# A change to a kernel

A Trainium2 kernel in Tile. Each change is traced through the code before it is run; then its result is given, and at the end why.

## The inputs

From the reference program:

~~~python
D_MODEL = 1024
BATCH = 1
SEQ = 256
DEPTH = 4
N_MIXERS = 3
BLOCK = 128
N_BUCKETS = 32
MAX_DISTANCE = 128
N_BIAS_CH = 16
DA_HEADS = 8
DA_QK_DIM = 64
DA_V_DIM = 2 * DA_QK_DIM
SB_HEADS = 16
SB_DIM = D_MODEL // SB_HEADS
SW_Q_HEADS = 16
SW_KV_HEADS = 4
SW_DIM = 64
SW_WINDOW = 128
D_FF = 2752
CONV_W = 3
EPS = 1e-6
NEG = -1e30
N_A = (DEPTH + 2) // 3
N_B = (DEPTH + 1) // 3
N_C = DEPTH // 3
DEPTH_2 = 1
D_MIX = D_MODEL
N_ATTN_HEADS = 8
ATTN_HEAD_DIM = 64
D_ATTN = N_ATTN_HEADS * ATTN_HEAD_DIM
D_POOL = D_MIX - D_ATTN
POOL_WINDOWS = (2, 4, 8, 16)
N_POOL_GROUPS = len(POOL_WINDOWS)
POOL_GROUP_DIM = D_POOL // N_POOL_GROUPS
D_IN = 3 * D_ATTN + D_POOL
MOBA_BLOCK = 256
MOBA_TOPK = 3
Q_CHUNK = 32
N_MEM = 256
XA_HEADS = 4
XA_HEAD_DIM = D_MODEL // XA_HEADS
D_FF_2 = 2816
MACARON_WEIGHT = 0.5
RMS_EPS = 1e-6
_drawn_inputs = setup_inputs
def setup_inputs(seed=0):
    out = dict(first_inputs(seed))
    for name, value in second_inputs(seed + 1).items():
        if name != "x":
            out[name + "_2"] = value
    return out
def setup_inputs(seed=0):
    import zlib
    import numpy as np
    out = dict(_drawn_inputs(seed))
    spreads = {}
    factors = {'sw_sinks': 4.658}
    for name, (base, spread) in spreads.items():
        noise = np.random.default_rng([zlib.crc32(name.encode()), seed]).standard_normal(out[name].shape)
        drawn = base * np.exp(spread * noise) if base else spread * noise
        out[name] = __import__('jax').numpy.asarray(drawn.astype(out[name].dtype))
    for name, factor in factors.items():
        out[name] = (out[name] * factor).astype(out[name].dtype)
    return out
~~~

## The kernel

This version passes the check below.

~~~python
import math
from contextlib import ExitStack, contextmanager
import numpy as np
import concourse.bacc as bacc
import concourse.bass as bass
import concourse.tile as tile
from concourse import bass_utils, mybir
F32 = mybir.dt.float32
F32R = mybir.dt.float32r
AF = mybir.ActivationFunctionType
OP = mybir.AluOpType
AX = mybir.AxisListType
PSUM = bass.MemoryType.PSUM
DRAM = bass.MemoryType.DRAM
ORDER = mybir.DependencyInfo(mybir.DependencyClass.NoSync, mybir.DependencyReason.DATA)
P = 128
T = 256
D = 1024
KT = 8
DEPTH = 4
D_FF = 2752
D_FF2 = 2816
NEG = -1e30
EPS = 1e-6
N_UNITS = 564
N_CHUNKS = N_UNITS // 2
GAINS = (
    ["attn_norm%d" % i for i in range(DEPTH)] + ["ffn_norm%d" % i for i in range(DEPTH)]
    + ["final_norm", "ffn1_pre_g_2", "ffn1_post_g_2", "mix_pre_g_2", "mix_post_g_2", "xa_pre_g_2",
       "mem_g_2", "xa_post_g_2", "ffn2_pre_g_2", "ffn2_post_g_2"]
)
GAIN_COL = {n: KT * i for i, n in enumerate(GAINS)}
CONV_COL = KT * len(GAINS)
N_UP = 43
SUBLN_COL = CONV_COL + DEPTH * 4 * N_UP
PSCALE_COL = SUBLN_COL + 2
SINK_COL = PSCALE_COL + 4
N_VEC = SINK_COL + 32
SW_HEADS = []
for _p in range(2):
    for _r in range(4):
        SW_HEADS.append((8 * _p + _r, 8 * _p + 4 + _r))
def up_cols(i):
    if i < 21:
        return [np.arange(128 * i, 128 * i + 128), np.arange(D_FF + 128 * i, D_FF + 128 * i + 128)]
    a = np.arange(128 * 21, D_FF)
    return [np.concatenate([a, D_FF + a])]
def t5_bucket(dist):
    d = np.maximum(dist, 0)
    large = 16 + (np.log(np.maximum(d, 1).astype(np.float32) / 16) / math.log(8.0) * 16).astype(np.int32)
    return np.where(d < 16, d, np.minimum(large, 31))
class Act:
    def __init__(self, h, l):
        self.h, self.l, self.done = h, l, set()
class Net:
    def __init__(self, tc, ctx, A):
        self.tc = tc
        self.nc = tc.nc
        self.A = A
        self.side = []
        self.silus = []
        pool = lambda n, b, **k: ctx.enter_context(tc.tile_pool(name=n, bufs=b, **k))
        self.const = pool("const", 1)
        self.res = pool("res", 1)
        self.stage = pool("stage", 4)
        self.wsp = pool("wsp", 5)
        self.tmp = pool("tmp", 2)
        self.pu = pool("pu", 3, space=PSUM)
        self.psd = pool("psd", 5, space=PSUM)
        self.dram = pool("dram", 1, space=DRAM)
        self.rec = []
        self.pos = 0
        self.n_dma = 0
        self.n_split = 0
        self.chunks = {}
        self.wunits = {}
        self.AHEAD = 3
        self.lo_engines = "V"
        self.lo_count = 0
        self.bt_bufs = 3
    def dma_to(self, c):
        while self.n_dma <= min(c, N_CHUNKS - 1):
            i = self.n_dma
            t = self.stage.tile([P, 2048], F32, tag="stage", name="stage")
            if i == 0:
                for q in range(4):
                    self.nc.sync.dma_start(out=t[:, q * 512:q * 512 + 512], in_=self.A["w"][i, :, q * 512:q * 512 + 512])
            else:
                self.nc.sync.dma_start(out=t, in_=self.A["w"][i])
            self.chunks[i] = t
            self.n_dma += 1
    def split_to(self, u):
        nc = self.nc
        while self.n_split <= min(u, N_UNITS - 1):
            i = self.n_split
            self.dma_to(i // 2 + 3)
            src = self.chunks[i // 2][:, (i % 2) * 1024:(i % 2) * 1024 + 1024]
            hi = self.wsp.tile([P, 1024], F32R, tag="whi", name="whi")
            lo = self.wsp.tile([P, 1024], F32R, tag="wlo", name="wlo")
            e = self.lo_engines[self.lo_count % len(self.lo_engines)]
            self.lo_count += 1
            eng = nc.gpsimd if e == "P" else nc.vector
            step = 512 if i < 2 else 1024
            for o in range(0, 1024, step):
                s = slice(o, o + step)
                nc.scalar.activation(hi[:, s], src[:, s], AF.Copy)
                eng.tensor_tensor(lo[:, s], src[:, s], hi[:, s].bitcast(F32), OP.subtract)
            self.wunits[i] = (hi, lo)
            self.n_split += 1
    def take(self, n=1):
        u, o = divmod(self.pos, 8)
        assert o + n <= 8
        if o == 4:
            self.split_to(u + self.AHEAD)
            self.wunits.pop(u - 1, None)
        self.pos += n
        hi, lo = self.wunits[u]
        return hi[:, o * 128:(o + n) * 128], lo[:, o * 128:(o + n) * 128]
    def wblock(self, name, idx, rows, cols):
        self.rec.append((name, idx, rows, cols))
        return self.take(1)
    def mm(self, out, lhsT, rhs, start, stop):
        self.nc.tensor.matmul(out, lhsT, rhs, start=start, stop=stop, skip_group_check=True)
    def fm(self, specs, act, kts, first=True, last=True, rows=None):
        ah, al = act.h, act.l
        for kt in kts:
            rw = rows[kt] if rows is not None else np.arange(128 * kt, 128 * kt + 128)
            n = len(rw)
            while kt not in act.done:
                self.tick(True)
            for out, name, idx, cols, clear in specs:
                hi, lo = self.wblock(name, idx, rw, cols)
                self.mm(out, hi[:n], ah[:n, kt], first and clear and kt == kts[0], False)
                self.mm(out, hi[:n], al[:n, kt], False, False)
                self.mm(out, lo[:n], ah[:n, kt], False, last and kt == kts[-1])
                self.tick()
    def tm(self, outs, name, idx, cols, act):
        ah, al = act.h, act.l
        for kt in range(KT):
            rw = np.arange(128 * kt, 128 * kt + 128)
            self.rec.append((name, idx, rw, cols[:128]))
            self.rec.append((name, idx, rw, cols[128:]))
            hi, lo = self.take(2)
            for t in range(2):
                ts = slice(128 * t, 128 * t + 128)
                self.mm(outs[t], ah[:, kt, ts], hi, kt == 0, False)
                self.mm(outs[t], al[:, kt, ts], hi, False, False)
                self.mm(outs[t], ah[:, kt, ts], lo, False, kt == KT - 1)
            self.tick()
    def spawn(self, gen, delay=0):
        self.side.append([self.pos + delay, gen])
    def tick(self, force=False):
        for item in list(self.side):
            if item in self.side and (force or item[0] <= self.pos):
                try:
                    item[0] = self.pos + next(item[1])
                except StopIteration:
                    self.side.remove(item)
    def drain(self):
        while self.side:
            self.tick(True)
    def ubank(self):
        return self.pu.tile([P, 512], F32, tag="u", name="u")
    def sbank(self):
        return self.psd.tile([P, 512], F32, tag="s", name="s")
    def gain(self, name, j):
        c = GAIN_COL[name] + j
        return self.vec[:, c:c + 1]
    def after(self, later, earlier):
        self.tc.add_manual_dep(later, earlier.name, ORDER, reason="activation table order")
    def pin(self):
        p = self.nc.scalar.preload_act_table_set("natural_log_exp_and_others").ins
        for i in self.silus:
            self.after(p, i)
        self.silus = []
        self.pinned = p
    def exp_ln(self, out, in_, func, **kw):
        i = self.nc.scalar.activation(out, in_, func, **kw).ins
        self.after(i, self.pinned)
    def silu(self, out, in_):
        i = self.nc.scalar.activation(out, in_, AF.Silu).ins
        self.after(i, self.pinned)
        self.silus.append(i)
    def new_act(self, tag="xt", pool=None):
        pool = pool or self.res
        h = pool.tile([P, KT, T], F32R, tag=tag + "h", name=tag + "h")
        l = pool.tile([P, KT, T], F32R, tag=tag + "l", name=tag + "l")
        return Act(h, l)
    def scaled_split(self, act, j, src, gcol):
        nc = self.nc
        h, l = act.h, act.l
        act.done.add(j)
        nc.scalar.activation(h[:, j], src, AF.Copy, scale=gcol)
        nc.vector.scalar_tensor_tensor(l[:, j], src, gcol, h[:, j].bitcast(F32), op0=OP.mult, op1=OP.subtract)
    def sumsq(self, j, src, n=KT, scale=None, key="ss"):
        nc = self.nc
        kw = {} if scale is None else {"scale": scale}
        if j == 0:
            self.acc = getattr(self, "acc", {})
            self.acc[key] = self.tmp.tile([P, T], F32, tag="acc" + key, name="acc" + key, bufs=1)
            nc.scalar.activation(self.acc[key], src, AF.Square, **kw)
            return
        sq = self.tmp.tile([P, T], F32, tag="sq", name="sq")
        nc.scalar.activation(sq, src, AF.Square, **kw)
        eng = nc.vector if j >= n - 2 or self.pos == 0 else nc.gpsimd
        eng.tensor_tensor(self.acc[key], self.acc[key], sq, OP.add)
    def ones_sum(self, acc):
        ps = self.sbank()
        self.mm(ps[:, :T], self.ones, acc, True, True)
        return ps[:, :T]
    def rsqrt_of(self, out, src, scale):
        nc = self.nc
        ln = self.tmp.tile([P, T], F32, tag="ln", name="ln", bufs=1)
        self.exp_ln(ln, src, AF.Ln, scale=scale, bias=self.eps)
        self.exp_ln(out, ln, AF.Exp, scale=-0.5)
    def norm_r(self, key="ss"):
        r = self.tmp.tile([P, T], F32, tag="r", name="r")
        self.rsqrt_of(r, self.ones_sum(self.acc[key]), 1.0 / D)
        return r
    def start_norm(self, f=None, tok=False, delay=10):
        self.r = self.rq = self.rtok = None
        def gen():
            self.r = self.norm_r()
            if f is not None:
                self.rq = self.tmp.tile([P, T], F32, tag="rq", name="rq", bufs=1)
                self.nc.scalar.activation(self.rq, self.r, AF.Copy, scale=f)
            yield 4
            if tok:
                self.rtok = self.tok_r(self.r)
        self.spawn(gen(), delay)
    def tok_r(self, r):
        ps = self.sbank()
        for t in range(2):
            self.nc.tensor.transpose(ps[:, 128 * t:128 * t + 128], r[:, 128 * t:128 * t + 128], self.ident)
        rt = self.tmp.tile([P, 2], F32, tag="rtok", name="rtok")
        self.nc.vector.tensor_copy(rt, ps[:, 0:T].rearrange("p (t c) -> p t c", t=2)[:, :, 0])
        return rt
    def feed(self, act, j, g):
        self.scaled_split(act, j, self.x[:, j], self.gain(g, j))
        self.sumsq(j, self.x[:, j])
    def out_proj(self, name, idx, act, rows, evac, order=tuple(range(KT))):
        cols = [np.arange(128 * c, 128 * c + 128) for c in range(KT)]
        banks = [self.ubank(), self.ubank()]
        at = lambda c: banks[c // 2][:, (c % 2) * T:(c % 2) * T + T]
        self.fm([(at(c), name, idx, cols[c], c % 2 == 0) for c in range(4)], act, order, rows=rows)
        self.drain()
        for c in range(4):
            evac(c, at(c))
        for c in range(4, KT):
            evac(c, self.unit(name, idx, cols[c], act, rows=rows))
    def residual_evac(self, act, g):
        def evac(c, ps):
            self.nc.vector.tensor_tensor(self.x[:, c], self.x[:, c], ps, OP.add)
            self.feed(act, c, g)
        return evac
    def scores(self, pool, qT, kT, khalf, bt, init):
        nc = self.nc
        s = pool.tile([P, 2, 384], F32, tag="s", name="s")
        mx = pool.tile([P, 4], F32, tag="mx", name="mx")
        ps = [self.sbank(), self.sbank()]
        for j in range(2):
            hs = slice(64 * j, 64 * j + 64)
            self.mm(ps[j][:, 0:128], qT[hs, 0:128], kT[hs, 0:128], True, True)
            self.mm(ps[j][:, 128:384], qT[hs, 128:256], kT[hs, 0:256], True, True)
        for j in range(2):
            for t in range(2):
                sl = slice(0, 128) if t == 0 else slice(128, 384)
                bs = slice(128, 256) if t == 0 else slice(0, 256)
                nc.vector.tensor_tensor_reduce(
                    s[:, j, sl], ps[j][:, sl], bt[:, j, bs], 1.0, init(j), OP.add, OP.max,
                    mx[:, 2 * j + t:2 * j + t + 1])
        nm = pool.tile([P, 4], F32, tag="nm", name="nm")
        sm = pool.tile([P, 4], F32, tag="sm", name="sm")
        nc.vector.tensor_scalar(nm, mx, -1.0, None, op0=OP.mult)
        for j in range(2):
            for t in range(2):
                sl = slice(0, 128) if t == 0 else slice(128, 384)
                c = 2 * j + t
                self.exp_ln(s[:, j, sl], s[:, j, sl], AF.Exp, bias=nm[:, c:c + 1],
                                     accum_out=sm[:, c:c + 1])
        return s, nm, sm
    def transposed(self, pool, a, ps):
        for i, o in ((0, 0), (1, 128), (2, 256)):
            self.nc.tensor.transpose(ps[:, o:o + 128], a[:, o:o + 128], self.ident)
    def load_bias(self, pool, kind, chans):
        bt = pool.tile([P, 2, 256], F32, tag="bt", name="bt", bufs=self.bt_bufs)
        c0, c1 = chans
        if kind == "alibi":
            self.nc.sync.dma_start(out=bt, in_=self.A["alibi"][c0:c0 + 2].rearrange("h p c -> p h c"))
            return bt
        first = self.rows_d[kind, c0]
        src = bass.AP(tensor=first.tensor, offset=first.offset + 127,
                      ap=[[383, P], [384 * P * (c1 - c0), 2], [1, 256]])
        self.nc.sync.dma_start(out=bt, in_=src)
        return bt
    def split_from(self, act, j, src):
        nc = self.nc
        h, l = act.h, act.l
        act.done.add(j)
        nc.scalar.activation(h[:, j], src, AF.Copy)
        nc.vector.tensor_tensor(l[:, j], src, h[:, j].bitcast(F32), OP.subtract)
    def da_head(self, pool, oT, h, slot, q, k, vget):
        nc = self.nc
        bt = self.bts.pop(h)
        s, nm, sm = self.scores(pool, q, k, None, bt, lambda j: -3e38)
        if h + 2 < 8:
            self.bts[h + 2] = self.load_bias(pool, 0, (2 * h + 4, 2 * h + 5))
        rs = pool.tile([P, 4], F32, tag="rs", name="rs")
        nc.vector.reciprocal(rs, sm)
        nc.vector.tensor_scalar(rs[:, 2:4], rs[:, 2:4], self.nlam[:, slot:slot + 1], None, op0=OP.mult)
        a = pool.tile([P, 384], F32, tag="a", name="a")
        for t in range(2):
            sl = slice(0, 128) if t == 0 else slice(128, 384)
            nc.vector.tensor_scalar(a[:, sl], s[:, 0, sl], rs[:, t:t + 1], None, op0=OP.mult)
            nc.vector.scalar_tensor_tensor(a[:, sl], s[:, 1, sl], rs[:, 2 + t:3 + t], a[:, sl],
                                           op0=OP.mult, op1=OP.add)
        yield 14
        ps = self.sbank()
        self.transposed(pool, a, ps)
        aT = pool.tile([P, 384], F32, tag="aT", name="aT")
        nc.scalar.activation(aT, ps[:, 0:384], AF.Copy)
        yield 3
        while vget(h) is None:
            yield 1
        v, vo = vget(h)
        po = self.sbank()
        o = po[:, 0:T]
        self.mm(o, v[:, 0, vo:vo + 128], aT[:, 0:256], True, False)
        self.mm(po[:, 128:256], v[:, 1, vo:vo + 128], aT[:, 256:384], False, True)
        sq = pool.tile([P, T], F32, tag="osq", name="osq")
        nc.scalar.activation(sq, o, AF.Square)
        yield 3
        ss = self.ones_sum(sq)
        ro = pool.tile([P, T], F32, tag="ro", name="ro")
        self.rsqrt_of(ro, ss, 1.0 / 128)
        f = pool.tile([P, T], F32, tag="of", name="of")
        nc.vector.scalar_tensor_tensor(f, o, self.subln[:, slot:slot + 1], ro, op0=OP.mult, op1=OP.mult)
        self.split_from(oT, h, f)
    def sb_block(self, pool, oT, b, q, k, vget):
        nc = self.nc
        zm = pool.tile([P, 2, 384], F32, tag="s", name="zm")
        e = pool.tile([P, 2, 384], F32, tag="e", name="e")
        sp = pool.tile([P, 2, 384], F32, tag="sp", name="sp")
        sh = pool.tile([P, 2, 384], F32R, tag="sh", name="sh")
        sl = pool.tile([P, 2, 384], F32R, tag="sl", name="sl")
        for j in range(2):
            hs = slice(64 * j, 64 * j + 64)
            ps = self.sbank()
            self.mm(ps[:, 0:256], k[hs, 0:128], q[hs, 0:256], True, True)
            self.mm(ps[:, 256:384], k[hs, 128:256], q[hs, 128:256], True, True)
            nc.vector.tensor_tensor(zm[:, j], ps[:, 0:384], self.sbmask, OP.add)
            nc.scalar.activation(e[:, j], zm[:, j], AF.Abs)
            self.exp_ln(e[:, j], e[:, j], AF.Exp, scale=-1.0)
            self.exp_ln(e[:, j], e[:, j], AF.Ln, bias=1.0)
            nc.vector.scalar_tensor_tensor(sp[:, j], zm[:, j], 0.0, e[:, j], op0=OP.max, op1=OP.add)
            nc.scalar.activation(sh[:, j], sp[:, j], AF.Copy)
            nc.vector.tensor_tensor(sl[:, j], sp[:, j], sh[:, j].bitcast(F32), OP.subtract)
        yield 24
        aT = pool.tile([P, 2, 384], F32, tag="aT2", name="aT2")
        c0 = self.sbank().rearrange("p (j q) -> p j q", j=2)
        c1 = self.sbank()[:, 0:256].rearrange("p (j q) -> p j q", j=2)
        for n, t in enumerate((sh, sl)):
            self.mm(c0, self.tri_r, t[:, :, 0:256], n == 0, False)
            self.mm(c0[:, :, 128:256], self.ones_r, t[:, :, 256:384], False, n == 1)
            self.mm(c1, self.tri_r, t[:, :, 256:384], n == 0, n == 1)
        nc.vector.tensor_tensor(aT[:, :, 0:256], zm[:, :, 0:256], c0, OP.subtract)
        nc.vector.tensor_tensor(aT[:, :, 256:384], zm[:, :, 256:384], c1, OP.subtract)
        self.exp_ln(aT, aT, AF.Exp)
        yield 6
        while vget(b) is None:
            yield 1
        self.pv_pair(oT, b, aT, vget(b), (0, 1))
    def pv_pair(self, oT, b, aT, vv, heads):
        v, vo = vv
        po = self.sbank()
        for j in range(2):
            vs = slice(vo + 64 * heads[j], vo + 64 * heads[j] + 64)
            hs = slice(64 * j, 64 * j + 64)
            self.mm(po[hs, 0:256], v[:, 0, vs], aT[:, j, 0:256], True, False)
            self.mm(po[hs, 128:256], v[:, 1, vs], aT[:, j, 256:384], False, True)
        self.split_from(oT, b, po[:, 0:T])
    def sm_block(self, pool, oT, b, q, k, vget, sinks, nxt):
        nc = self.nc
        bt = self.bts.pop(b)
        if sinks is None:
            init = lambda j: -3e38
        else:
            init = lambda j: sinks[:, 2 * j:2 * j + 1]
        s, nm, sm = self.scores(pool, q, k, None, bt, init)
        nxt(b)
        if sinks is not None:
            es = pool.tile([P, 4], F32, tag="es", name="es")
            nc.vector.tensor_tensor(es, sinks, nm, OP.add)
            self.exp_ln(es, es, AF.Exp)
            nc.vector.tensor_tensor(sm, sm, es, OP.add)
        rs = pool.tile([P, 4], F32, tag="rs", name="rs")
        nc.vector.reciprocal(rs, sm)
        for j in range(2):
            for t in range(2):
                sl = slice(0, 128) if t == 0 else slice(128, 384)
                nc.vector.tensor_scalar(s[:, j, sl], s[:, j, sl], rs[:, 2 * j + t:2 * j + t + 1], None, op0=OP.mult)
        yield 24
        aT = pool.tile([P, 2, 384], F32, tag="aT2", name="aT2")
        for j in range(2):
            ps = self.sbank()
            self.transposed(pool, s[:, j], ps)
            nc.scalar.activation(aT[:, j], ps[:, 0:384], AF.Copy)
        yield 3
        while vget(b) is None:
            yield 1
        self.pv_pair(oT, b, aT, vget(b), (0, 1))
    def scaled(self, pool, ps, r, tag, bufs=4):
        t = pool.tile([P, T], F32, tag=tag, name=tag, bufs=bufs)
        self.nc.vector.tensor_tensor(t, ps, r, OP.mult)
        return t
    def v_unit(self, pool, name, idx, c0, xt, bufs=2):
        bank = self.ubank()
        outs = [bank[:, 0:256], self.ubank()[:, 0:256]]
        self.tm(outs, name, idx, np.arange(c0, c0 + 256), xt)
        v = pool.tile([P, 2, 256], F32, tag="v", name="v", bufs=bufs)
        for t in range(2):
            self.nc.scalar.activation(v[:, t], outs[t], AF.Copy, scale=self.rtok[:, t:t + 1])
        return v
    def unit(self, name, idx, cols, act, kts=tuple(range(KT)), rows=None):
        u = self.ubank()
        self.fm([(u[:, :T], name, idx, cols, True)], act, kts, rows=rows)
        return u[:, :T]
    def units(self, name, idx, cols, act, kts=tuple(range(KT)), rows=None):
        us = [self.ubank()[:, :T] for _ in cols]
        self.fm([(u, name, idx, c, True) for u, c in zip(us, cols)], act, kts, rows=rows)
        return us
    def attn_layer(self, layer, xt):
        mixer, slot = layer % 3, layer // 3
        with ExitStack() as st:
            pool = st.enter_context(self.tc.tile_pool(name="attn%d" % layer, bufs=2))
            oT = self.new_act("o", st.enter_context(self.tc.tile_pool(name="attno%d" % layer, bufs=1)))
            name = ("da_w_qkv", "sb_w_qkv", "sw_w_qkv")[mixer]
            blk = lambda c: np.arange(c, c + 128)
            self.start_norm(0.125, True)
            if layer == 0:
                self.spawn(self.small_constants(), 10)
            vs = {}
            rows = None
            self.lo_engines = "VVP"
            if mixer == 2:
                self.bts = {b: self.load_bias(pool, 1, SW_HEADS[b]) for b in range(2)}
                vget = lambda b: vs.get(0) and (vs[0], 128 * (b // 4))
                def nxt(b):
                    if b + 2 < 8:
                        self.bts[b + 2] = self.load_bias(pool, 1, SW_HEADS[b + 2])
                def block(b, ps):
                    q = self.scaled(pool, ps, self.rq, "q")
                    sk = self.vec[:, SINK_COL + 4 * b:SINK_COL + 4 * b + 4]
                    self.spawn(self.sm_block(pool, oT, b, q, kk[b // 4], vget, sk, nxt), 2)
                rows = [np.concatenate([np.arange(64 * h, 64 * h + 64) for h in SW_HEADS[b]]) for b in range(8)]
                k0, k1, q0 = self.units(name, slot, [blk(D), blk(D + 128), rows[0]], xt)
                kk = [self.scaled(pool, k, self.r, "k%d" % i, 1) for i, k in enumerate((k0, k1))]
                block(0, q0)
                vs[0] = self.v_unit(pool, name, slot, D + 256, xt)
                for b in range(1, 8):
                    block(b, self.unit(name, slot, rows[b], xt))
            else:
                vget = lambda h: vs.get(h // 2) and (vs[h // 2], 128 * (h % 2))
                early = layer == 0
                if early:
                    vs[0] = self.v_unit(pool, name, slot, 2 * D, xt, 3)
                if mixer == 0:
                    self.bts = {h: self.load_bias(pool, 0, (2 * h, 2 * h + 1)) for h in range(2)}
                for h in range(8):
                    cols = [blk(128 * h), blk(D + 128 * h)]
                    if h == 0:
                        q, k = self.units(name, slot, cols, xt)
                        q = self.scaled(pool, q, self.rq, "q")
                        k = self.scaled(pool, k, self.r, "k")
                    else:
                        q = self.scaled(pool, self.unit(name, slot, cols[0], xt), self.rq, "q")
                        k = self.scaled(pool, self.unit(name, slot, cols[1], xt), self.r, "k")
                    if mixer == 0:
                        self.spawn(self.da_head(pool, oT, h, slot, q, k, vget), 2)
                    else:
                        self.spawn(self.sb_block(pool, oT, h, q, k, vget), 2)
                    if h % 2 and h // 2 not in vs:
                        vs[h // 2] = self.v_unit(pool, name, slot, 2 * D + 128 * (h - 1), xt, 3)
            xf = self.new_act()
            self.out_proj("w_o", layer, oT, rows, self.residual_evac(xf, "ffn_norm%d" % layer))
        return xf
    def ffn_layer(self, layer, xf, nxt):
        nc = self.nc
        name = "ffn_w_up"
        cv = lambda i, part, tap: self.vec[:, CONV_COL + ((layer * 4 + tap) * N_UP + 2 * i + part):][:, 0:1]
        with ExitStack() as st:
            pool = st.enter_context(self.tc.tile_pool(name="ffn%d" % layer, bufs=2))
            gp = st.enter_context(self.tc.tile_pool(name="ffng%d" % layer, bufs=1))
            gh = gp.tile([P, 22, T], F32R, tag="gh", name="gh")
            gl = gp.tile([P, 22, T], F32R, tag="gl", name="gl")
            ga = Act(gh, gl)
            ub = [gp.tile([P, 2, 258], F32, tag="ub%d" % i, name="ub%d" % i) for i in range(3)]
            for t in ub:
                nc.gpsimd.memset(t[:, :, 0:2], 0.0)
            self.lo_engines = "VP"
            self.start_norm(delay=12)
            order = [0, 21] + list(range(1, 21))
            lead = [up_cols(0), up_cols(21)]
            banks = [self.ubank(), self.ubank()]
            self.fm([(b[:, p * T:p * T + T], name, layer, cols, p == 0)
                     for b, parts in zip(banks, lead) for p, cols in enumerate(parts)], xf, range(KT))
            for n, i in enumerate(order):
                parts = up_cols(i)
                np_ = len(parts)
                if n < 2:
                    bank = banks[n]
                else:
                    bank = self.ubank()
                    for p, cols in enumerate(parts):
                        self.fm([(bank[:, p * T:p * T + T], name, layer, cols, True)], xf, range(KT))
                r = self.r
                u = ub[n % 3]
                nc.vector.tensor_tensor(
                    u[:, 0:np_, 2:258], bank[:, 0:np_ * T].rearrange("p (a t) -> p a t", t=T),
                    r.unsqueeze(1).to_broadcast([P, np_, T]), OP.mult)
                y = pool.tile([P, 2, T], F32, tag="y", name="y")
                for p in range(np_):
                    nc.scalar.activation(y[:, p], u[:, p, 2:258], AF.Identity, scale=cv(i, p, 2), bias=cv(i, p, 3))
                    for tap in (1, 0):
                        nc.vector.scalar_tensor_tensor(y[:, p], u[:, p, tap:tap + T], cv(i, p, tap), y[:, p],
                                                       op0=OP.mult, op1=OP.add)
                m = P if np_ == 2 else 64
                gs = pool.tile([P, T], F32, tag="gs", name="gs")
                self.silu(gs[:m], y[:m, 0])
                g = pool.tile([P, T], F32, tag="g", name="g")
                if np_ == 2:
                    nc.vector.tensor_tensor(g, gs, y[:, 1], OP.mult)
                else:
                    nc.scalar.activation(g[:64], y[64:128, 0], AF.Copy)
                    nc.vector.tensor_tensor(g[:64], gs[:64], g[:64], OP.mult)
                nc.scalar.activation(gh[:m, i], g[:m], AF.Copy)
                nc.vector.tensor_tensor(gl[:m, i], g[:m], gh[:m, i].bitcast(F32), OP.subtract)
            self.pin()
            xn = self.new_act()
            rows = [np.arange(128 * kt, min(128 * kt + 128, D_FF)) for kt in range(22)]
            self.lo_engines = "VVP"
            def after(c, ps):
                nc.vector.tensor_tensor(self.x[:, c], self.x[:, c], ps, OP.add)
                nxt(xn, c)
            self.down("ffn_w_down", layer, ga, order, after, rows)
        return xn
    def down(self, name, idx, act, order, after, rows=None):
        act.done.update(range(22))
        cols = [np.arange(128 * c, 128 * c + 128) for c in range(KT)]
        for c, u in enumerate(self.units(name, idx, cols[:2], act, order, rows)):
            after(c, u)
        for c in range(2, KT):
            after(c, self.unit(name, idx, cols[c], act, order, rows))
    def swiglu(self, tag, xt, rget, after):
        nc = self.nc
        with ExitStack() as st:
            pool = st.enter_context(self.tc.tile_pool(name=tag, bufs=2))
            gp = st.enter_context(self.tc.tile_pool(name=tag + "g", bufs=1))
            gh = gp.tile([P, 22, T], F32R, tag="gh", name="gh")
            gl = gp.tile([P, 22, T], F32R, tag="gl", name="gl")
            ga = Act(gh, gl)
            self.lo_engines = "VVP"
            rget()
            names = ["%s_%s_2" % (tag, w) for w in ("w_gate", "w_up")]
            blk = lambda i: np.arange(128 * i, 128 * i + 128)
            banks = [self.ubank(), self.ubank()]
            self.fm([(banks[i][:, p * T:p * T + T], names[p], 0, blk(i), p == 0) for i in range(2) for p in range(2)],
                    xt, range(KT))
            for i in range(22):
                if i < 2:
                    bank = banks[i]
                else:
                    bank = self.ubank()
                    for p in range(2):
                        self.fm([(bank[:, p * T:p * T + T], names[p], 0, blk(i), True)], xt, range(KT))
                r = self.r
                u = pool.tile([P, 2, T], F32, tag="u", name="u")
                nc.vector.tensor_tensor(u, bank.rearrange("p (a t) -> p a t", t=T),
                                        r.unsqueeze(1).to_broadcast([P, 2, T]), OP.mult)
                gs = pool.tile([P, T], F32, tag="gs", name="gs")
                self.silu(gs, u[:, 0])
                g = pool.tile([P, T], F32, tag="g", name="g")
                nc.vector.tensor_tensor(g, gs, u[:, 1], OP.mult)
                nc.scalar.activation(gh[:, i], g, AF.Copy)
                nc.vector.tensor_tensor(gl[:, i], g, gh[:, i].bitcast(F32), OP.subtract)
            self.pin()
            self.down(tag + "_w_down_2", 0, ga, range(22), after)
    def post_evac(self, gcol):
        def after(c, ps):
            self.nc.scalar.activation(self.f[:, c], ps, AF.Copy, scale=gcol(c))
            self.sumsq(c, ps, key="post")
        return after
    def post_apply(self, act, g):
        nc = self.nc
        r = self.norm_r("post")
        yield 2
        for c in range(KT):
            eng = nc.gpsimd if c % 2 else nc.vector
            eng.tensor_tensor(self.f[:, c], self.f[:, c], r, OP.mult)
            nc.vector.tensor_tensor(self.x[:, c], self.x[:, c], self.f[:, c], OP.add)
            self.feed(act, c, g)
            yield 4
    def finish(self, out):
        nc = self.nc
        r = self.norm_r("post")
        for c in range(KT):
            eng = nc.gpsimd if c % 3 == 2 else nc.vector
            eng.tensor_tensor(self.f[:, c], self.f[:, c], r, OP.mult)
            eng.tensor_tensor(self.x[:, c], self.x[:, c], self.f[:, c], OP.add)
            nc.sync.dma_start(out=out[:, c], in_=self.x[:, c])
    def mem_units(self, n0, n1):
        nc = self.nc
        for n in range(n0, n1):
            if n < 8:
                if n == 0:
                    def rmem():
                        self.rmem = self.norm_r("mem")
                        yield 6
                        self.rmtok = self.tok_r(self.rmem)
                    self.spawn(rmem(), 0)
                ps = self.unit("xa_wkv_2", 0, np.arange(128 * n, 128 * n + 128), self.mt)
                nc.vector.tensor_tensor(self.mK[:, n], ps, self.rmem, OP.mult)
            elif n % 2 == 0:
                i = (n - 8) // 2
                outs = [self.ubank()[:, 0:256], self.ubank()[:, 0:256]]
                self.tm(outs, "xa_wkv_2", 0, np.arange(D + 256 * i, D + 256 * i + 256), self.mt)
                for t in range(2):
                    nc.scalar.activation(self.mV[:, t, 256 * i:256 * i + 256], outs[t], AF.Copy,
                                         scale=self.rmtok[:, t:t + 1])
    def pool_group(self, pool, oT, g, ps):
        nc = self.nc
        p = pool.tile([P, 272], F32, tag="pp", name="pp")
        nc.gpsimd.memset(p[:, 0:16], 0.0)
        nc.vector.tensor_tensor(p[:, 16:272], ps, self.r, OP.mult)
        ic = pool.tile([P, T], F32, tag="ic", name="ic", bufs=1)
        nc.sync.dma_start(out=ic, in_=self.A["invcnt"][g])
        yield 1
        src = p
        for i in range(g + 1):
            sh = 1 << i
            dst = pool.tile([P, 272], F32, tag="ps%d" % (i % 2), name="ps%d" % (i % 2), bufs=1)
            nc.gpsimd.memset(dst[:, 0:sh], 0.0)
            nc.gpsimd.tensor_tensor(dst[:, sh:272], src[:, sh:272], src[:, 0:272 - sh], OP.add)
            src = dst
        d = pool.tile([P, T], F32, tag="pd", name="pd", bufs=1)
        nc.gpsimd.tensor_tensor(d, src[:, 16:272], ic, OP.mult)
        nc.gpsimd.tensor_tensor(d, d, p[:, 16:272], OP.subtract)
        yield 12
        b = self.sbank()
        y = b[:, :T]
        self.mm(y, self.pool_w[:, g], d, True, True)
        self.scaled_split(oT, 4 + g, y, self.vec[:, PSCALE_COL + g:PSCALE_COL + g + 1])
    def mix(self, xt, pool, oT):
        self.bt_bufs = 2
        self.lo_engines = "VVP"
        self.bts = {b: self.load_bias(pool, "alibi", (2 * b, 2 * b + 1)) for b in range(2)}
        vs = {}
        vget = lambda b: vs.get(b // 2) and (vs[b // 2], 128 * (b % 2))
        def nxt(b):
            if b + 2 < 4:
                self.bts[b + 2] = self.load_bias(pool, "alibi", (2 * b + 4, 2 * b + 5))
        for b in range(4):
            c = np.arange(128 * b, 128 * b + 128)
            if b == 0:
                self.start_norm(0.125, True)
                p, q, k = self.units("w_in_2", 0, [1536 + c, c, 512 + c], xt)
                self.spawn(self.pool_group(pool, oT, b, p))
                q = self.scaled(pool, q, self.rq, "q", 3)
                k = self.scaled(pool, k, self.r, "k", 3)
            else:
                self.spawn(self.pool_group(pool, oT, b, self.unit("w_in_2", 0, 1536 + c, xt)))
                q = self.scaled(pool, self.unit("w_in_2", 0, c, xt), self.rq, "q", 3)
                k = self.scaled(pool, self.unit("w_in_2", 0, 512 + c, xt), self.r, "k", 3)
            self.spawn(self.sm_block(pool, oT, b, q, k, vget, None, nxt), 2)
            if b % 2:
                vs[b // 2] = self.v_unit(pool, "w_in_2", 0, 1024 + 128 * (b - 1), xt, bufs=2)
    def xa_head(self, pool, oT, h, q):
        nc = self.nc
        ps = self.sbank()
        for t in range(2):
            for kt in range(2):
                self.mm(ps[:, 256 * t:256 * t + 256], q[kt][:, 128 * t:128 * t + 128], self.mK[:, 2 * h + kt],
                        kt == 0, kt == 1)
        mx = pool.tile([P, 4], F32, tag="mx", name="mx")
        sm = pool.tile([P, 4], F32, tag="sm", name="sm")
        rs = pool.tile([P, 4], F32, tag="rs", name="rs")
        s = pool.tile([P, 2, 256], F32, tag="s", name="s")
        nc.vector.tensor_reduce(mx[:, 0:2], ps.rearrange("p (t m) -> p t m", t=2), AX.X, OP.max)
        nc.vector.tensor_scalar(mx[:, 2:4], mx[:, 0:2], -1.0, None, op0=OP.mult)
        for t in range(2):
            self.exp_ln(s[:, t], ps[:, 256 * t:256 * t + 256], AF.Exp, bias=mx[:, 2 + t:3 + t],
                                 accum_out=sm[:, t:t + 1])
        nc.vector.reciprocal(rs[:, 0:2], sm[:, 0:2])
        for t in range(2):
            nc.vector.tensor_scalar(s[:, t], s[:, t], rs[:, t:t + 1], None, op0=OP.mult)
        yield 10
        pt = self.sbank()
        for kt in range(2):
            for t in range(2):
                nc.tensor.transpose(pt[:, 256 * kt + 128 * t:256 * kt + 128 * t + 128],
                                    s[:, t, 128 * kt:128 * kt + 128], self.ident)
        aT = pool.tile([P, 2, 256], F32, tag="aT2", name="aT2")
        nc.scalar.activation(aT, pt.rearrange("p (k q) -> p k q", k=2), AF.Copy)
        yield 3
        po = self.sbank()
        for e in range(2):
            for kt in range(2):
                self.mm(po[:, 256 * e:256 * e + 256], self.mV[:, kt, 256 * h + 128 * e:256 * h + 128 * e + 128],
                        aT[:, kt], kt == 0, kt == 1)
        h_, l_ = oT.h, oT.l
        oT.done.update((2 * h, 2 * h + 1))
        nc.scalar.activation(h_[:, 2 * h:2 * h + 2], po.rearrange("p (e q) -> p e q", e=2), AF.Copy)
        nc.vector.tensor_tensor(l_[:, 2 * h:2 * h + 2], po.rearrange("p (e q) -> p e q", e=2),
                                h_[:, 2 * h:2 * h + 2].bitcast(F32), OP.subtract)
    def xa(self, xt, pool, oT):
        self.lo_engines = "VVP"
        self.start_norm(1.0 / 16)
        blk = lambda n: np.arange(128 * n, 128 * n + 128)
        for h in range(4):
            ps = self.units("xa_wq_2", 0, [blk(2 * h), blk(2 * h + 1)], xt)
            q = [self.scaled(pool, p, self.rq, "q", 5) for p in ps]
            self.spawn(self.xa_head(pool, oT, h, q), 2)
    def prelude(self, small):
        nc, A, c = self.nc, self.A, self.const
        tile_ = lambda n, s, d=F32: c.tile(s, d, name=n)
        self.x = self.res.tile([P, KT, T], F32, name="x")
        self.vec = tile_("vec", [P, N_VEC])
        self.rb = small.tile([32, 16], F32, name="rb")
        self.oh = small.tile([32, 384], F32, name="oh")
        self.mk = small.tile([16, 2, 384], F32, name="mk")
        self.rv = small.tile([16, 2, 384], F32, name="rv")
        self.lamt = small.tile([P, 4, 2, 64], F32, name="lamt")
        self.lprod = small.tile([P, 4, 64], F32, name="lprod")
        self.tri = small.tile([P, P], F32, name="tri")
        self.ident = tile_("ident", [P, P])
        self.ones = tile_("ones", [P, P])
        self.ones_r = tile_("ones_r", [P, P], F32R)
        self.tri_r = tile_("tri_r", [P, P], F32R)
        self.eps = tile_("eps", [P, 1])
        self.sbmask = tile_("sbmask", [P, 384])
        self.pool_w = tile_("pool_w", [P, 4, P])
        self.nlam = tile_("nlam", [P, 2])
        self.subln = tile_("subln", [P, 2])
        self.ghalf = tile_("ghalf", [P, 2, KT])
        self.gfin = tile_("gfin", [P, KT])
        nc.scalar.dma_start(out=self.vec[:, :CONV_COL], in_=A["vec"][:, :CONV_COL])
        self.dma_to(0)
        for t, n in ((self.rb, "rel_bias"), (self.oh, "onehot"), (self.mk, "bmask"), (self.ident, "ident")):
            nc.gpsimd.dma_start(out=t, in_=A[n])
        for j in range(0, KT, 2):
            nc.scalar.dma_start(out=self.x[:, j:j + 2], in_=A["xT"][:, j:j + 2])
        self.dma_to(1)
        self.pin()
        nc.vector.memset(self.ones, 1.0)
        nc.vector.memset(self.eps, EPS)
        xt = self.new_act()
        self.scaled_split(xt, 0, self.x[:, 0], self.gain("attn_norm0", 0))
        self.split_to(0)
        self.bias_rows()
        for j in range(1, KT):
            self.scaled_split(xt, j, self.x[:, j], self.gain("attn_norm0", j))
            if j in (3, 5, 7):
                self.split_to(j // 2)
        for j in range(KT):
            self.sumsq(j, self.x[:, j])
        self.dma_to(3)
        return xt
    def bias_rows(self):
        nc = self.nc
        pb = self.sbank()
        self.mm(pb[:16, 0:384], self.rb, self.oh, True, True)
        self.rows_d = self.dram.tile([2, 16, P, 384], F32, name="rows_d")
        for n in range(2):
            nc.vector.tensor_tensor(self.rv[:, n], pb[:16, 0:384], self.mk[:, n], OP.add)
            for c0, c1 in ((0, 4), (4, 16)) if n == 0 else ((0, 16),):
                src = self.rv[c0:c1, n].unsqueeze(1).to_broadcast([c1 - c0, P, 384])
                nc.gpsimd.dma_start(out=self.rows_d[n, c0:c1], in_=src)
    def small_constants(self):
        nc, A = self.nc, self.A
        for t, n in ((self.lamt, "lam"), (self.tri, "tri"), (self.sbmask, "sbmask"), (self.pool_w, "pool_w")):
            nc.gpsimd.dma_start(out=t, in_=A[n])
        nc.gpsimd.dma_start(out=self.vec[:, CONV_COL:], in_=A["vec"][:, CONV_COL:])
        yield 10
        nc.vector.tensor_copy(self.ones_r, self.ones)
        nc.vector.tensor_copy(self.tri_r, self.tri)
        lam, pr = self.lamt, self.lprod
        nc.vector.tensor_tensor(pr, lam[:, :, 0], lam[:, :, 1], OP.mult)
        ls = self.tmp.tile([P, 4], F32, tag="ls", name="ls", bufs=1)
        nc.vector.tensor_reduce(ls, pr, AX.X, OP.add)
        self.exp_ln(ls, ls, AF.Exp)
        col = lambda g: self.vec[:, GAIN_COL[g]:GAIN_COL[g] + KT]
        for s in range(2):
            li = 0.8 - 0.6 * math.exp(-0.3 * (3 * s))
            nl = self.nlam[:, s:s + 1]
            nc.vector.tensor_tensor(nl, ls[:, 2 * s + 1:2 * s + 2], ls[:, 2 * s:2 * s + 1], OP.subtract)
            nc.vector.tensor_scalar(nl, nl, -li, None, op0=OP.add)
            nc.vector.tensor_scalar(self.subln[:, s:s + 1], self.vec[:, SUBLN_COL + s:SUBLN_COL + s + 1], 1.0 - li,
                                    None, op0=OP.mult)
        for n, g in enumerate(("ffn1_post_g_2", "ffn2_post_g_2")):
            nc.vector.tensor_scalar(self.ghalf[:, n], col(g), 0.5, None, op0=OP.mult)
        nc.vector.tensor_tensor(self.gfin, col("final_norm"), col("ffn1_pre_g_2"), OP.mult)
        yield 1
    def final_feed(self, act, j):
        x = self.x[:, j]
        self.scaled_split(act, j, x, self.gfin[:, j:j + 1])
        self.sumsq(j, x)
        self.sumsq(j, x, scale=self.gain("final_norm", j), key="fin")
    def start_final(self):
        self.r = None
        self.spawn(self.final_r(), 10)
    def final_r(self):
        nc = self.nc
        r = self.norm_r()
        ss = self.ones_sum(self.acc["fin"])
        t = self.tmp.tile([P, T], F32, tag="fin", name="fin", bufs=1)
        nc.vector.tensor_tensor(t, ss, r, OP.mult)
        nc.vector.tensor_tensor(t, t, r, OP.mult)
        rr = self.tmp.tile([P, T], F32, tag="rr", name="rr", bufs=1)
        self.rsqrt_of(rr, t, 1.0 / D)
        nc.vector.tensor_tensor(rr, rr, r, OP.mult)
        self.r = rr
        for j in range(KT):
            yield 8
            nc.vector.scalar_tensor_tensor(self.x[:, j], self.x[:, j], self.gain("final_norm", j), r,
                                           op0=OP.mult, op1=OP.mult)
    def run(self, out):
        pe_order = lambda: self.tc.manual_schedule(engines={mybir.EngineType.PE})
        with self.tc.tile_pool(name="small", bufs=1) as small:
            with self.tc.manual_schedule():
                xt = self.prelude(small)
            with pe_order():
                xf = self.attn_layer(0, xt)
        with pe_order():
            self.body(xf, out)
    def body(self, xf, out):
        nc = self.nc
        def nxt_of(layer):
            if layer + 1 < DEPTH:
                return lambda act, c: self.feed(act, c, "attn_norm%d" % (layer + 1))
            return self.final_feed
        xt = self.ffn_layer(0, xf, nxt_of(0))
        for layer in range(1, DEPTH):
            xf = self.attn_layer(layer, xt)
            xt = self.ffn_layer(layer, xf, nxt_of(layer))
        with ExitStack() as st:
            b2 = st.enter_context(self.tc.tile_pool(name="b2", bufs=1))
            self.f = b2.tile([P, KT, T], F32, name="f")
            mp = st.enter_context(self.tc.tile_pool(name="mt", bufs=1))
            self.mt = self.new_act("mt", mp)
            def load_mem():
                for j in range(KT):
                    m = mp.tile([P, T], F32, tag="mem", name="mem", bufs=2)
                    nc.sync.dma_start(out=m, in_=self.A["memT"][:, j])
                    yield 8
                    self.scaled_split(self.mt, j, m, self.gain("mem_g_2", j))
                    self.sumsq(j, m, key="mem")
                    yield 8
            self.spawn(load_mem(), 30)
            self.swiglu("ffn1", xt, self.start_final, self.post_evac(lambda c: self.ghalf[:, 0, c:c + 1]))
            with ExitStack() as s2:
                kv = s2.enter_context(self.tc.tile_pool(name="kv", bufs=1))
                self.mK = kv.tile([P, KT, T], F32, name="mK")
                self.mV = kv.tile([P, 2, D], F32, name="mV")
                xm = self.new_act()
                self.spawn(self.post_apply(xm, "mix_pre_g_2"), 7)
                self.mem_units(0, 8)
                self.drain()
                oT = self.new_act("o", kv)
                with self.tc.tile_pool(name="mix", bufs=2) as pool:
                    self.mix(xm, pool, oT)
                    self.out_proj("w_out_2", 0, oT, None,
                                  self.post_evac(lambda c: self.gain("mix_post_g_2", c)), (0, 1, 4, 5, 6, 7, 2, 3))
                xx = self.new_act()
                self.spawn(self.post_apply(xx, "xa_pre_g_2"), 9)
                self.mem_units(8, 16)
                self.drain()
                oT = self.new_act("o", kv)
                with self.tc.tile_pool(name="xa", bufs=2) as pool:
                    self.xa(xx, pool, oT)
                    self.out_proj("xa_wo_2", 0, oT, None, self.post_evac(lambda c: self.gain("xa_post_g_2", c)))
            xl = self.new_act()
            self.spawn(self.post_apply(xl, "ffn2_pre_g_2"))
            self.drain()
            self.swiglu("ffn2", xl, self.start_norm, self.post_evac(lambda c: self.ghalf[:, 1, c:c + 1]))
            self.finish(out)
        assert self.pos == N_UNITS * 8, self.pos
def constants():
    f = np.float32
    m = np.arange(384)
    dist = 255 - m
    onehot = np.zeros((32, 384), f)
    onehot[t5_bucket(dist), m] = 1.0
    causal = np.where((dist >= 0) & (m < 383), 0.0, NEG).astype(f)
    window = np.where((dist >= 0) & (dist < 128), 0.0, NEG).astype(f)
    bmask = np.ascontiguousarray(np.broadcast_to(np.stack([causal, window]), (16, 2, 384)))
    i = np.arange(P)[:, None]
    c = np.arange(256)[None, :]
    dt = 128 + i - c
    slopes = (2.0 ** (-8.0 * np.arange(1, 9) / 8)).astype(f)
    alibi = np.where(dt >= 0, -(slopes[:, None, None] * dt.astype(f)), f(NEG)).astype(f)
    k = np.arange(P)[:, None]
    q = np.arange(256)[None, :]
    sbmask = np.concatenate([np.where(k < q, 0.0, NEG), np.where(128 + k < q[:, 128:], 0.0, NEG)], axis=1).astype(f)
    tri = (np.arange(P)[:, None] >= np.arange(P)[None, :]).astype(f)
    cnt = np.stack([np.minimum(np.arange(256) + 1, w) for w in (2, 4, 8, 16)]).astype(f)
    invcnt = np.ascontiguousarray(np.broadcast_to((f(1.0) / cnt)[:, None], (4, P, 256)))
    return {"ident": np.eye(P, dtype=f), "onehot": onehot, "bmask": bmask, "alibi": alibi, "sbmask": sbmask,
            "tri": tri, "invcnt": invcnt}
def feature_major(a):
    return np.ascontiguousarray(a.reshape(T, KT, P).transpose(2, 1, 0))
def kernel(**inputs):
    inputs = {n: np.asarray(a) for n, a in inputs.items()}
    f = np.float32
    arrays = constants()
    arrays["xT"] = feature_major(inputs["x"])
    arrays["memT"] = feature_major(inputs["mem_2"])
    arrays["rel_bias"] = inputs["rel_bias"]
    arrays["lam"] = np.ascontiguousarray(np.broadcast_to(inputs["da_lambda"].reshape(1, 4, 2, 64), (P, 4, 2, 64)))
    arrays["pool_w"] = np.ascontiguousarray(inputs["pool_w_2"][0].transpose(1, 0, 2))
    vec = np.zeros((P, N_VEC), f)
    for n in GAINS:
        if n[:-1] in ("attn_norm", "ffn_norm"):
            g = inputs[n[:-1]][int(n[-1])]
        else:
            g = inputs[n].reshape(D)
        vec[:, GAIN_COL[n]:GAIN_COL[n] + KT] = g.reshape(KT, P).T
    for layer in range(DEPTH):
        for i in range(22):
            for p, cols in enumerate(up_cols(i)):
                for tap in range(4):
                    src = inputs["ffn_conv_w"][layer, tap] if tap < 3 else inputs["ffn_conv_b"][layer]
                    vec[:, CONV_COL + (layer * 4 + tap) * N_UP + 2 * i + p] = src[cols]
    vec[:, SUBLN_COL:SUBLN_COL + 2] = inputs["da_subln"].T
    vec[:, PSCALE_COL:PSCALE_COL + 4] = inputs["pool_scale_2"].reshape(4, P).T
    for b in range(8):
        for j in range(2):
            vec[:, SINK_COL + 4 * b + 2 * j:SINK_COL + 4 * b + 2 * j + 2] = inputs["sw_sinks"][0, SW_HEADS[b][j]]
    arrays["vec"] = vec
    nc = bacc.Bacc("TRN2", target_bir_lowering=False, num_devices=1)
    A = {}
    for n, a in arrays.items():
        A[n] = nc.dram_tensor(n, a.shape, F32, kind="ExternalInput").ap()
    A["w"] = nc.dram_tensor("w", (N_CHUNKS, P, 2048), F32, kind="ExternalInput").ap()
    out = nc.dram_tensor("outT", (P, KT, T), F32, kind="ExternalOutput").ap()
    with tile.TileContext(nc) as tc, ExitStack() as ctx:
        net = Net(tc, ctx, A)
        net.run(out)
    w = np.zeros((N_CHUNKS, P, 2048), f)
    for n, (name, idx, rows, cols) in enumerate(net.rec):
        c, o = divmod(n, 16)
        src = inputs[name][idx]
        w[c, :len(rows), o * 128:o * 128 + 128] = src[rows][:, cols] if len(rows) < 128 or rows[-1] - rows[0] != 127 \
            else src[rows[0]:rows[0] + 128][:, cols]
    arrays["w"] = w
    names = [n for n in arrays]
    r = bass_utils.run_bass_kernel_spmd(nc, [{n: arrays[n] for n in names}], core_ids=[0])
    o = r.results[0]["outT"]
    return np.ascontiguousarray(o.transpose(2, 1, 0).reshape(1, T, D))
~~~

## The check

Each version is built for the chip and then run in the instruction-level simulator with its race detector on. The run must end, and the outputs must be finite and agree with the reference within bounds. A version can fail by a data race, a semaphore race, a deadlock, NaN or inf, wrong values, a read of memory that it has not written, or a refusal by the build. The simulator fills memory that was never written with NaN and refuses most reads of bytes that still belong to an earlier tile. Tile gives a tile its slot at its first write; tiles of one tag take their slots in the order in which the code first writes them, while other ready work may be reordered; a deadlock over slots is found when the kernel is built.

## Change 1, to the kernel above

~~~diff
--- before.py
+++ after.py
@@ -411,7 +411,7 @@
         self.pv_pair(oT, b, aT, vget(b), (0, 1))
     def scaled(self, pool, ps, r, tag, bufs=4):
         t = pool.tile([P, T], F32, tag=tag, name=tag, bufs=bufs)
-        self.nc.vector.tensor_tensor(t, ps, r, OP.mult)
+        self.scaled_ins = self.nc.vector.tensor_tensor(t, ps, r, OP.mult).ins
         return t
     def v_unit(self, pool, name, idx, c0, xt, bufs=2):
         bank = self.ubank()
@@ -438,7 +438,7 @@
             blk = lambda c: np.arange(c, c + 128)
             self.start_norm(0.125, True)
             if layer == 0:
-                self.spawn(self.small_constants(), 10)
+                self.spawn(self.small_constants(), 34)
             vs = {}
             rows = None
             self.lo_engines = "VVP"
@@ -774,17 +774,17 @@
             nc.vector.tensor_tensor(self.rv[:, n], pb[:16, 0:384], self.mk[:, n], OP.add)
             for c0, c1 in ((0, 4), (4, 16)) if n == 0 else ((0, 16),):
                 src = self.rv[c0:c1, n].unsqueeze(1).to_broadcast([c1 - c0, P, 384])
-                nc.gpsimd.dma_start(out=self.rows_d[n, c0:c1], in_=src)
+                self.rows_dma = nc.gpsimd.dma_start(out=self.rows_d[n, c0:c1], in_=src).ins
     def small_constants(self):
         nc, A = self.nc, self.A
         for t, n in ((self.lamt, "lam"), (self.tri, "tri"), (self.sbmask, "sbmask"), (self.pool_w, "pool_w")):
-            nc.gpsimd.dma_start(out=t, in_=A[n])
-        nc.gpsimd.dma_start(out=self.vec[:, CONV_COL:], in_=A["vec"][:, CONV_COL:])
-        yield 10
-        nc.vector.tensor_copy(self.ones_r, self.ones)
-        nc.vector.tensor_copy(self.tri_r, self.tri)
+            self.after(nc.gpsimd.dma_start(out=t, in_=A[n]).ins, self.rows_dma)
+        self.after(nc.gpsimd.dma_start(out=self.vec[:, CONV_COL:], in_=A["vec"][:, CONV_COL:]).ins, self.rows_dma)
+        yield 20
         lam, pr = self.lamt, self.lprod
-        nc.vector.tensor_tensor(pr, lam[:, :, 0], lam[:, :, 1], OP.mult)
+        for i in (nc.vector.tensor_copy(self.ones_r, self.ones), nc.vector.tensor_copy(self.tri_r, self.tri),
+                  nc.vector.tensor_tensor(pr, lam[:, :, 0], lam[:, :, 1], OP.mult)):
+            self.after(i.ins, self.scaled_ins)
         ls = self.tmp.tile([P, 4], F32, tag="ls", name="ls", bufs=1)
         nc.vector.tensor_reduce(ls, pr, AX.X, OP.add)
         self.exp_ln(ls, ls, AF.Exp)
@@ -797,7 +797,7 @@
             nc.vector.tensor_scalar(self.subln[:, s:s + 1], self.vec[:, SUBLN_COL + s:SUBLN_COL + s + 1], 1.0 - li,
                                     None, op0=OP.mult)
         for n, g in enumerate(("ffn1_post_g_2", "ffn2_post_g_2")):
-            nc.vector.tensor_scalar(self.ghalf[:, n], col(g), 0.5, None, op0=OP.mult)
+            nc.gpsimd.tensor_scalar(self.ghalf[:, n], col(g), 0.5, None, op0=OP.mult)
         nc.vector.tensor_tensor(self.gfin, col("final_norm"), col("ffn1_pre_g_2"), OP.mult)
         yield 1
     def final_feed(self, act, j):
~~~

### Trace

1. The diff, hunk by hunk.
 - `scaled`: keeps the Vector multiply's instruction in `self.scaled_ins`; same tile, tag and slots.
 - `attn_layer`: the `small_constants` generator is spawned with delay 34 instead of 10.
 - `bias_rows`: keeps the last `rows_d` DMA instruction in `self.rows_dma`.
 - `small_constants`, first part: five GpSimd DMAs (`lamt`, `tri`, `sbmask`, `pool_w`, the tail of `vec`) each get an ORDER edge from `rows_dma`; the first yield is 20 instead of 10.
 - `small_constants`, second part: the `ones_r` and `tri_r` copies and the `lprod` product get an ORDER edge from `scaled_ins`.
 - `ghalf`: its `tensor_scalar` moves from Vector to GpSimd.

2. `self.scaled_ins`: is it set before it is read? It is read in the second part of `small_constants`. The first `scaled` calls follow the q and k units of head 0. Whether the second part comes later is a matter of positions, counted in steps 3 and 4. The edge goes from one Vector instruction to another that is traced later, so it points forward.

3. Positions in layer 0. `prelude` calls no `take`, so `self.pos` is 0 when `attn_layer(0, xt)` starts. `self.start_norm(0.125, True)` appends an item due at 10. `self.spawn(self.small_constants(), 34)` appends an item due at 34.
 - `early` is true, so `v_unit` runs first. `tm` does eight trips of `self.take(2)` and one tick each: pos 2, 4, ..., 16. At pos 10 the norm generator runs and yields 4; at 14 it runs `tok_r` and ends. `self.rtok` exists before `v_unit` uses it at 16.
 - For h == 0, `units` passes two specs to `fm`; each of 8 kt trips takes two blocks with a tick after each: pos 17 through 32. No item is due.
 - `scaled` runs twice at pos 32 and sets `rq`-based q, `r`-based k and `scaled_ins`.
 - `self.spawn(self.da_head(...), 2)` appends an item due at 34. The list is then [small_constants 34, da_head0 34].

4. Could a forced tick have run `small_constants` earlier? `fm` forces only in `while kt not in act.done`. `prelude` calls `scaled_split(xt, j, ...)` for j = 0 and then 1 through 7, and each does `act.done.add(j)`, so `done` holds 0 to 7 for `xt`. No force occurs. `drain` is called in `out_proj`, after all heads. Nothing else advances the generator.

5. The tick at pos 34, during head 1's q unit. `tick` walks the list in order.
 - `small_constants` is first: it issues the five DMAs, then reaches `yield 20`, so it is due at 54.
 - `da_head` for h = 0 is next, with 34 <= 34. Its first part runs `scores`, then `nc.vector.reciprocal(rs, sm)`, then `nc.vector.tensor_scalar(rs[:, 2:4], rs[:, 2:4], self.nlam[:, slot:slot + 1], ...)`.

6. Who writes `nlam` before that? `prelude` allocates it with `tile_("nlam", [P, 2])`. The only writers are the two lines in the second part of `small_constants`: `nc.vector.tensor_tensor(nl, ls[...], ls[...], OP.subtract)` and `nc.vector.tensor_scalar(nl, nl, -li, ...)`. That part is now traced at pos 54, so head 0's read at 34 is traced 20 positions before any write of the tile. In the version above, the generator was due at 10 and then at 20, so `nlam` was written at pos 20, well before 34. Does some edge or reordering close this? Dependencies follow traced accesses, so a read traced first gets no wait on a later write; the later write instead would wait on the read. No line writes `nlam` in between.

7. Head 1. Its q unit covers pos 33 to 40 and its k unit 41 to 48; its `da_head` is spawned at 48 and due at 50. Its first part reads `nlam` at 50, again before 54. Head 2 covers 49 to 64 and is due at 66, after the write. So two of eight heads read the tile unwritten.

8. `subln`, read by head 0 late. Head 0's parts: due at 34, yield 14 gives 48, yield 3 gives 51 (`vget(0)` is already set), yield 3 gives 54. At the tick of pos 54 the list order places `small_constants` before `da_head0`, so the `subln` writes are traced first. That read closes by list order, with no position to spare.

9. The DMA edges. `rows_dma` is the last GpSimd DMA of `bias_rows`, traced inside `prelude`, and the five DMAs come later on the same queue. The edges carry no semaphore and point forward, so they close no cycle. The DMA into `vec[:, CONV_COL:]` feeds `subln` at 54 and later the conv columns; both are traced after the DMA.

10. `ones_r`, `tri_r`, `sbmask`. Their readers are in `sb_block`, which belongs to layer 1; all are written in layer 0. `pool_w` is read in `mix`. These close by position.

11. The Vector edges. At pos 54 `scaled_ins` is head 1's k multiply, traced at 48. The edges run from it to the later copies, on one engine and forward in the trace. No instruction before that multiply depends on those copies, so no cycle arises.

12. `ghalf` on GpSimd: input `self.vec` gain columns and output `ghalf` are fp32 SBUF tiles, and the scalar is an immediate. The Trainium skill's PSUM page bars GpSimd from PSUM, and no PSUM operand is here. Its readers are `post_evac` calls in `body`, far later. It closes.

13. Pool lifetimes: `lamt`, `lprod` and `tri` sit in `small`, which closes after `attn_layer(0, xt)`. The generator finishes just after pos 54, and `drain` in `out_proj` would end it in any case. It closes.

14. Weighing. The only open item is the `nlam` read of heads 0 and 1, fixed by trace positions and so present on every schedule. `nlam` gets its slot at its first write, which is traced after these reads; the bytes read are unwritten, and NaN in `rs[:, 2:4]` would be only the consequence. The forecast is a read of memory that was never written, at head 0's `tensor_scalar` on `rs[:, 2:4]`.

Verdict before the run: it reads memory that it has not written, or goes out of bounds (chance of passing: 3 in 100).

### Result

The version read memory that it had not written, or went out of bounds.

~~~text
RuntimeError: Attempt to read data for sbuf tensor nlam_99 (id: 22) accessed memory that's uninitialized
~~~

## Trying a fix

Step 6 found this fault, and step 7 its second occurrence. The message's `nlam_99` is the `nlam` tile; 99 and id 22 are likely build numbering. Both writes at position 54 must precede the position 34 read, yet follow the first `scaled_ins`, set at position 32.

~~~diff
--- before.py
+++ after.py
@@ -439,5 +439,5 @@
             self.start_norm(0.125, True)
             if layer == 0:
-                self.spawn(self.small_constants(), 34)
+                self.spawn(self.small_constants(), 14)
             vs = {}
             rows = None
~~~

The DMAs are traced at 14. The second part follows at 34, where `small_constants` still precedes `da_head` in the list, so `nlam` is written before both early reads. `scaled_ins` is then head 0's k multiply, traced at 32. The margin is list order alone at 34, and its edges point forward. The GpSimd `ghalf` write, which the first failure hid, is the remaining small risk. Chance of passing: 93 in 100.

The patched version passed the check.

The run confirms that tracing the `nlam` writes ahead of head 0's read removes the fault; the patched version was not run on a chip. The patch cures it, keeping `yield 20`, the ORDER edges and the GpSimd `ghalf`. It gives up the spawn delay of 34, so the DMAs are traced at 14, and it relies on the list order at 34. No run tested the hunks alone.

## Why change 1 failed

The deciding rule, from the code, is that `tick` advances side generators by position, while Tile takes dependencies from accesses in traced order: a read traced before the only writes has nothing to wait for. Before the change, 10 plus `yield 10` put the writes at 20, ahead of the first `da_head` at 34. A chip would be harmed as well (not run): the code would scale head 0's and head 1's second softmax by stale bytes.

The trace in hindsight. Steps 5 and 6 decided it, and step 7's recount for heads 1 and 2 holds. Step 8's tie at 54 for `subln` also holds, by list order; in the patched version those writes move to 34 and the tie is gone. The result settles that an unwritten read of `nlam` is what stops the run; that head 0's read is the one met is likely, since the message does not name the instruction. The patched version, which keeps the ORDER edges and the GpSimd `ghalf`, gives no sign of a fault in the places closed in steps 9 to 12.

To carry over. When a delay or yield of a position-driven generator changes, add up the position at which each of its writes is traced and compare it with the first reader's position, here 54 against 34 for `nlam`. At equal positions the order of the list decides, as at 34 in the patched version.
